# A change to a kernel

A Trainium2 kernel in Tile. Each change is traced through the code before it is run; then its result is given, and at the end why.

## The inputs

From the reference program:

~~~python
D_MODEL = 2048
BATCH = 1
SEQ = 256
DEPTH = 1
GLA_HEADS = 4
GLA_DK = (D_MODEL // 2) // GLA_HEADS
GLA_DV = D_MODEL // GLA_HEADS
GLA_GATE_RANK = 16
GLA_GATE_NORMALIZER = 16.0
GLA_CHUNK = 64
MLA_HEADS = 16
MLA_Q_RANK = D_MODEL // 4
MLA_KV_RANK = 512
MLA_NOPE = 128
MLA_ROPE = 64
MLA_V = 128
ROPE_THETA = 10000.0
Q_BLOCK = 128
FFN_HIDDEN = ((8 * D_MODEL // 3 + 255) // 256) * 256
NORM_EPS = 1e-6
N_MOD = 6
IN_WIDTHS = (GLA_HEADS * GLA_DK, GLA_HEADS * GLA_DK, GLA_HEADS * GLA_DV, GLA_HEADS * GLA_DV,
             GLA_GATE_RANK, MLA_Q_RANK, MLA_KV_RANK, MLA_ROPE, D_MODEL, D_MODEL)
IN_TOTAL = sum(IN_WIDTHS)
DEPTH_2 = 2
HEAD_DIM = 128
RET_HEADS = 6
RET_W = RET_HEADS * HEAD_DIM
RET_CHUNK = 128
DIFF_HEADS = 4
DIFF_QK = HEAD_DIM // 2
DIFF_W = DIFF_HEADS * HEAD_DIM
LRU_W = 768
LRU_BLOCKS = 8
LRU_BW = LRU_W // LRU_BLOCKS
CONV_W = 4
LRU_C = 8.0
D_MIX = RET_W + DIFF_W + LRU_W
D_IN = sum(SPLIT_SIZES)
EPS = 1e-6
_drawn_inputs = setup_inputs
def setup_inputs(seed=0):
    out = dict(first_inputs(seed))
    for name, value in second_inputs(seed + 1).items():
        if name != "x":
            out[name + "_2"] = value
    return out
def setup_inputs(seed=0):
    import zlib
    import numpy as np
    out = dict(_drawn_inputs(seed))
    spreads = {}
    factors = {'norm_mix_g': 5.543,
     'gla_onorm_g': 8.0,
     'mla_q_norm_g': 8.0,
     'mla_kv_norm_g': 8.0,
     'norm_ffn_g': 4.69,
     'lru_ba_2': 49.81,
     'lru_bx_2': 25.188}
    for name, (base, spread) in spreads.items():
        noise = np.random.default_rng([zlib.crc32(name.encode()), seed]).standard_normal(out[name].shape)
        drawn = base * np.exp(spread * noise) if base else spread * noise
        out[name] = __import__('jax').numpy.asarray(drawn.astype(out[name].dtype))
    for name, factor in factors.items():
        out[name] = (out[name] * factor).astype(out[name].dtype)
    return out
~~~

## The kernel

This version passes the check below. Parts that the changes do not touch are left out, as marked.

~~~python
import math
from contextlib import ExitStack
import numpy as np
import concourse.bass as bass
import concourse.tile as tile
from concourse import mybir
from concourse._compat import with_exitstack
F32 = mybir.dt.float32
F32R = mybir.dt.float32r
I32 = mybir.dt.int32
AF = mybir.ActivationFunctionType
ALU = mybir.AluOpType
AX = mybir.AxisListType
PSUM = bass.MemoryType.PSUM
P = 128
S = 256
D = 2048
KT = D // P
NT = S // P
EPS = 1e-6
FFN = 5632
O_Q, O_K, O_V, O_G, O_LAT, O_GA, O_GB = 0, 1024, 2048, 4096, 6144, 7248, 9296
N_LAT = 1104
L_GK, L_CQ, L_CKV, L_KR = 0, 16, 528, 1040
# ... lines 25 to 30 stand in the diff
    ident = np.eye(P, dtype=f)
    i = np.arange(P)
    cmask = np.where(i[None, :] <= i[:, None], 0.0, -1e30).astype(f)
    tri = ((i[:, None] <= i[None, :]) & (i[:, None] // 64 == i[None, :] // 64)).astype(f) / f(16.0)
    jj, ii = i[:, None], i[None, :]
    masks = [((ii // 128 == jj // 128) & (ii // 64 == 1) & (jj // 64 == 0))]
    for g in LEVELS:
        masks.append((ii // (2 * g) == jj // (2 * g)) & (ii // g % 2 == 1) & (jj // g % 2 == 0))
    masks.append(ii == jj)
# ... lines 40 to 45 left out
    rel = (np.arange(S)[None, :] - i[:, None]).astype(np.float64)
    dec = np.where(rel >= 0, np.exp(np.maximum(rel, 0)[None] * lg[:, None, None]), 0.0) * 128.0 ** -0.5
    dec = np.ascontiguousarray(dec.astype(f).transpose(1, 0, 2))
    return {"c_ident": ident, "c_cmask": cmask, "c_tri": tri, "c_gmask": np.ascontiguousarray(gmask),
            "c_inv": inv, "c_decay": dec}
@with_exitstack
def tile_two_blocks(ctx: ExitStack, tc: tile.TileContext, I: dict, out: bass.AP, stop=None):
    nc = tc.nc
    vec, act, pe = nc.vector, nc.scalar, nc.tensor
    pool = lambda name, bufs=1, **k: tc.tile_pool(name=name, bufs=bufs, **k)
# ... lines 56 to 63 stand in the diff
    px = ctx.enter_context(pool("px", 2, space=PSUM))
    def const(name, shape, src):
        t = cp.tile(shape, F32, name=name)
        nc.sync.dma_start(t, src)
        return t
    ident = const("ident", [P, P], I["c_ident"])
    x_in = I["x"][0]
    X = cp.tile([P, NT, D], F32, name="X")
    cs = ExitStack()
    stp = cs.enter_context(pool("stp"))
    stg = stp.tile([P, P], F32, name="stg")
    rows = lambda ap: ap.rearrange("(r p) -> r p", p=P)
    nc.sync.dma_start(stg[0:16], rows(I["c"][0]))
    nc.sync.dma_start(stg[16:32], rows(I["norm_mix_g"][0]))
    nc.sync.dma_start(stg[32:128], rows(I["ada_b"][0]))
    for t in range(NT):
        nc.sync.dma_start(X[:, t], x_in[t * P:(t + 1) * P, :])
    stg2 = stp.tile([64, P], F32, name="stg2")
    nc.sync.dma_start(stg2[0:16], rows(I["norm_ffn_g"][0]))
    for l in range(2):
        nc.sync.dma_start(stg2[16 + 16 * l:32 + 16 * l], rows(I["pre_norm_g_2"][l]))
    nc.sync.dma_start(stg2[48:52], rows(I["mla_q_norm_g"][0]))
    nc.sync.dma_start(stg2[52:56], rows(I["mla_kv_norm_g"][0]))
    nc.sync.dma_start(stg2[56:58], I["diff_subln_g_2"])
    nc.sync.dma_start(stg2[58:62], rows(I["gla_onorm_g"][0]))
    nc.sync.dma_start(stg2[62:64], I["diff_subln_g_2"])
    cmask = const("cmask", [P, P], I["c_cmask"])
    ones = cp.tile([P, P], F32, name="ones")
    vec.memset(ones, 1.0)
    def ptile(pool_, shape, tag):
        return pool_.tile(shape, F32, tag=tag, name=tag)
    def transpose_cols(src, n, w, name):
        ps = ptile(pt, [P, 4, P], "tp")
        pe.transpose(ps[0:w, 0, 0:n], src, ident[0:n, 0:n])
        t = cp.tile([w, n], F32, name=name)
# ... lines 99 to 102 left out
    cs.close()
    cT = cp.tile([P, KT], F32, name="cT")
    act.activation(cT, vc[:, 0:16], AF.Silu)
    g_mix, ada_bT = vc[:, 16:32], vc[:, 32:128]
    g_ffn = vc2[:, 0:16]
# ... lines 108 to 110 left out
    def rstd(ss, n, count, name):
        v = sm.tile([P, n], F32, tag="rs_v" + str(n), name="rs_v")
        y = sm.tile([P, n], F32, tag=name, name=name)
        w = sm.tile([P, n], F32, tag="rs_w" + str(n), name="rs_w")
        vec.tensor_scalar(v, ss, 1.0 / count, EPS, ALU.mult, ALU.add)
        vec.tensor_scalar(y.bitcast(I32), v.bitcast(I32), -0.5, 1597463007.0, ALU.mult, ALU.add)
        for _ in range(3):
            if n == 1:
                vec.tensor_scalar(w, y, y, v, ALU.mult, ALU.mult)
# ... lines 120 to 122 left out
            vec.tensor_scalar(w, w, -0.5, 0.5, ALU.mult, ALU.add)
            if n == 1:
                vec.scalar_tensor_tensor(y, y, w, y, ALU.mult, ALU.add)
# ... lines 126 to 129 left out
    def sumsq(src, dst):
        n = src.shape[-1]
        junk = ev.tile([P, 512], F32, tag="junk", name="junk", bufs=1)
        act.activation(junk[:, 0:n], src, AF.Square, accum_out=dst)
    def row_rstd(ssc, name):
        s = sm.tile([P, 1], F32, tag="ssum", name="ssum")
        vec.reduce_sum(s, ssc, axis=AX.X)
        return rstd(s, 1, D, name)
# ... lines 138 to 157 stand in the diff
            gb = blocks[g0:g0 + group]
            W = [wblock(w, r0, nk, n0, nw) for (_, r0, nk) in gb]
            for t in range(NT):
                sl = slice(t * P, (t + 1) * P)
                for bi, (k0, _, nk) in enumerate(gb):
                    H, L = W[bi]
                    for k in range(nk):
                        first = g0 + bi == 0 and k == 0
                        last = g0 + bi == nb - 1 and k == nk - 1
                        o = ps[t][:, 0:nw]
                        pe.matmul(o, AH[:, k0 + k, sl], L[:, k, 0:nw], start=first, stop=False)
                        pe.matmul(o, AH[:, k0 + k, sl], H[:, k, 0:nw], start=False, stop=False)
# ... lines 170 to 175 stand in the diff
        for q in range(n):
            pe.transpose(ps[:, q], src[:, q * P:(q + 1) * P], ident)
        sl = (slice(None), slice(k0, k0 + n), slice(t * P, (t + 1) * P))
        if gain is None:
            split(AH[sl], AL[sl], ps[:, 0:n])
            return
        tmp = ev.tile([P, 4, P], F32, tag="tT", name="tT", bufs=2)
        for q in range(n):
            if shift is None:
                act.mul(tmp[:, q], ps[:, q], gain[:, q:q + 1])
            else:
                act.activation(tmp[:, q], ps[:, q], AF.Identity, scale=gain[:, q:q + 1], bias=shift[:, q:q + 1])
        split(AH[sl], AL[sl], tmp[:, 0:n])
    def norm_to_T(src, r, A, t, gain, shift=None, width=D):
        for c in range(width // 512):
            xs = ev.tile([P, 512], F32, tag="ev", name="xs")
# ... lines 192 to 236 stand in the diff
        tl = lambda name, dt=F32: tp_.tile([P, NT, P], dt, name=name)
        pos_i = tp_.tile([P, 2, NT], I32, name="pos_i")
        pos_f = tp_.tile([P, 2, NT], F32, name="pos_f")
        nc.sync.dma_start(pos_i[:, 0], I["positions"][0].rearrange("(t p) -> p t", p=P))
        nc.sync.dma_start(pos_i[:, 1], I["positions_2"][0].rearrange("(t p) -> p t", p=P))
        inv = tp_.tile([P, P], F32, name="inv")
        nc.sync.dma_start(inv, I["c_inv"][0].partition_broadcast(P))
        vec.tensor_copy(pos_f, pos_i)
        ang = tl("ang")
        for t in range(NT):
            vec.tensor_scalar(ang[:, t, 0:32], inv[:, 0:32], pos_f[:, 0, t:t + 1], None, ALU.mult)
            vec.tensor_scalar(ang[:, t, 32:128], inv[:, 32:128], pos_f[:, 1, t:t + 1], None, ALU.mult)
        MAGIC = 1.5 * 2.0 ** 23
        TWO_PI = 2.0 * math.pi
        def parts(v, bits):
            res = []
            for b in bits:
                e = math.floor(math.log2(abs(v))) - b + 1
                p_ = float(np.float32(round(v / 2.0 ** e) * 2.0 ** e)) if b < 24 else float(np.float32(v))
                res.append(p_)
# ... lines 257 to 260 left out
        def wrap(v):
            vec.tensor_scalar(tmp, v, 1.0 / TWO_PI, MAGIC, ALU.mult, ALU.add)
            vec.tensor_scalar(tmp, tmp, MAGIC, None, ALU.subtract)
            for p_ in C2PI:
                vec.scalar_tensor_tensor(v, tmp, -p_, v, ALU.mult, ALU.add)
        def rnd(dst, src, q):
            vec.tensor_scalar(dst, src, MAGIC * q, None, ALU.add)
            vec.tensor_scalar(dst, dst, MAGIC * q, None, ALU.subtract)
        def fold(v, q):
# ... lines 270 to 273 left out
            acc = tl("fa%d" % int(math.log2(q)))
            vec.tensor_scalar(kk, kk, 1.0 / q, None, ALU.mult)
            vec.tensor_scalar(acc, kk, ca, None, ALU.mult)
            wrap(acc)
            vec.scalar_tensor_tensor(acc, kk, cb, acc, ALU.mult, ALU.add)
            return acc
# ... lines 280 to 287 left out
        vec.tensor_scalar(tmp, ang, -1.0, None, ALU.mult)
        vec.tensor_tensor(tmp, tmp, ang, ALU.max)
        vec.tensor_scalar(tmp, tmp, -1.0, math.pi / 2, ALU.mult, ALU.add)
        act.activation(trig[:, 0], tmp, AF.Sin)
    def rope(dst, src, t, c0, half, nh, tmp):
        cos = trig[:, 0, t, c0:c0 + half].unsqueeze(1)
        sin = trig[:, 1, t, c0:c0 + half].unsqueeze(1).broadcast_to([P, nh, half])
        s4 = src.rearrange("p (h c f) -> p h c f", c=2, f=half)
        d4 = dst.rearrange("p (h c f) -> p h c f", c=2, f=half)
        t4 = tmp.rearrange("p (h c f) -> p h c f", c=2, f=half)
        for c in range(2):
            vec.tensor_mul(d4[:, :, c], s4[:, :, c], cos.broadcast_to([P, nh, half]))
            vec.tensor_mul(t4[:, :, c], s4[:, :, 1 - c], sin)
# ... lines 301 to 319 stand in the diff
        cqT = (mp.tile([P, 4, S], F32R, name="cqh"), mp.tile([P, 4, S], F32R, name="cql"))
        ckT = (mp.tile([P, 4, S], F32R, name="ckh"), mp.tile([P, 4, S], F32R, name="ckl"))
        krT = mp.tile([P, S], F32, name="krT")
        gkT = cp.tile([17, S], F32, name="gkT")
        vec.memset(gkT, 1.0)
        for t in range(NT):
            for (o0, A, g, nm) in ((L_CQ, cqT, g_lq, "r_cq"), (L_CKV, ckT, g_lkv, "r_ck")):
                ss = sm.tile([P, 1], F32, tag="ss" + nm, name="ss")
                sumsq(lat[:, t, o0:o0 + 512], ss)
                norm_to_T(lat[:, t, o0:o0 + 512], rstd(ss, 1, 512, nm), A, t, g, None, 512)
            kr = ev.tile([P, 512], F32, tag="ev", name="kr")
            rope(kr[:, 0:64], lat[:, t, L_KR:L_KR + 64], t, 0, 32, 1, kr[:, 64:128])
            vec.tensor_copy(kr[:, 64:128], kr[:, 0:64])
            ps = ptile(pt, [P, 4, P], "tp")
            pe.transpose(ps[:, 0], kr[:, 0:128], ident)
            vec.tensor_copy(krT[:, t * P:(t + 1) * P], ps[:, 0])
            ps = ptile(pt, [P, 4, P], "tp")
            pe.transpose(ps[0:16, 0], lat[:, t, 0:16], ident)
            vec.tensor_copy(gkT[0:16, t * P:(t + 1) * P], ps[0:16, 0])
# ... lines 339 to 347 stand in the diff
                qr = ev.tile([P, 256], F32, tag="qr", name="qr", bufs=1)
                act.copy(q[:, 0:384], ps)
                q3 = q[:, 0:384].rearrange("p (h f) -> p h f", h=2)
                s4 = q3[:, :, 128:192].rearrange("p h (c f) -> p h c f", c=2)
                d4 = qr[:, 0:128].rearrange("p (h c f) -> p h c f", h=2, c=2)
                t4 = qr[:, 128:256].rearrange("p (h c f) -> p h c f", h=2, c=2)
# ... lines 354 to 360 left out
                pst = ptile(pt, [P, 4, P], "tp")
                pe.transpose(pst[:, 0], q[:, 0:128], ident)
                pe.transpose(pst[:, 1], q[:, 192:320], ident)
                pe.transpose(pst[:, 2], qr[:, 0:128], ident)
                act.copy(qT[:, :, t * P:(t + 1) * P], pst[:, 0:3])
            def ev_kv(t, ps):
                k = ev.tile([P, 512], F32, tag="ev", name="k")
                p4 = ps.rearrange("p (h c f) -> p h c f", h=2, c=2)
                act.copy(k[:, 0:256].rearrange("p (h f) -> p h f", h=2), p4[:, :, 0])
                act.copy(v[:, t], p4[:, :, 1])
                pst = ptile(pt, [P, 4, P], "tp")
                for hh in range(2):
                    pe.transpose(pst[:, hh], k[:, hh * P:(hh + 1) * P], ident)
                act.copy(kT[:, :, t * P:(t + 1) * P], pst[:, 0:2])
            lin(cqT, wuq, pr * 384, 384, ev_q)
            lin(ckT, wukv, pr * 512, 512, ev_kv)
            return qT, kT, v
        def mla_att(pr, qT, kT, v):
            for hh in range(2):
                ps = ptile(px, [P, 512], "px")
                r64 = slice(hh * 64, hh * 64 + 64)
                segs = ((0, 0, 128), (1, 128, 256))
                for (t, o0, nk) in segs:
                    pe.matmul(ps[:, o0:o0 + nk], qT[:, hh, t * P:(t + 1) * P], kT[:, hh, 0:nk], start=True, stop=False)
                    pe.matmul(ps[:, o0:o0 + nk], qT[r64, 2, t * P:(t + 1) * P], krT[r64, 0:nk], start=False, stop=True)
                dg = ps[:, 0:384].rearrange("p (b f) -> p b f", f=P)[:, 0:3:2]
                vec.tensor_tensor(dg, dg, cmask.unsqueeze(1).broadcast_to([P, 2, P]), ALU.add)
                mx = sm.tile([P, 2], F32, tag="mx", name="mx")
                e = ev.tile([P, 384], F32, tag="e", name="e", bufs=2)
                den = sm.tile([P, 2], F32, tag="den", name="den")
                for (t, o0, nk) in segs:
                    vec.reduce_max(mx[:, t:t + 1], ps[:, o0:o0 + nk], axis=AX.X)
                vec.tensor_scalar(mx, mx, -SC, None, ALU.mult)
                for (t, o0, nk) in segs:
                    act.activation(e[:, o0:o0 + nk], ps[:, o0:o0 + nk], AF.Exp, scale=SC, bias=mx[:, t:t + 1],
                                   accum_out=den[:, t:t + 1])
                vec.reciprocal(den, den)
                for (t, o0, nk) in segs:
                    vec.tensor_scalar(e[:, o0:o0 + nk], e[:, o0:o0 + nk], den[:, t:t + 1], None, ALU.mult)
                pst = ptile(pt, [P, 4, P], "tp")
                for b in range(3):
                    pe.transpose(pst[:, b], e[:, b * P:(b + 1) * P], ident)
                pT = ev.tile([P, 3, P], F32, tag="pT", name="pT", bufs=2)
                vec.tensor_copy(pT, pst[:, 0:3])
                po = ptile(px, [P, 512], "px")
                pe.matmul(po[:, 0:256], v[:, 0, hh], pT[:, 0:2].rearrange("p b f -> p (b f)"), start=True, stop=False)
# ... lines 407 to 412 stand in the diff
            if prev is not None:
                mla_att(pr - 1, *prev)
            prev = cur
# ... lines 416 to 430 stand in the diff
        gp = c2.enter_context(pool("glap"))
        gp2 = c2.enter_context(pool("glap2", 2))
        gmask = gp.tile([P, 8, P], F32, name="gmask")
# ... lines 434 to 442 stand in the diff
            nc.sync.dma_start(gkw[0:16], I["gla_gk_w"][0, :, hc])
            nc.sync.dma_start(gkw[16:17], I["gla_gk_b"][0:1, hc])
            for t in range(NT):
                ps = ptile(px, [P, 512], "px")
                z = ps[:, 0:256]
                pe.matmul(z, gkT[:, t * P:(t + 1) * P], gkw, start=True, stop=True)
                e = ev.tile([P, 384], F32, tag="e", name="ge", bufs=2)[:, 0:256]
                u = ev.tile([P, 512], F32, tag="ev", name="gu")
# ... lines 451 to 453 left out
                vec.tensor_scalar(b, e, 1.0, None, ALU.add)
                act.activation(a, b, AF.Ln)
                vec.scalar_tensor_tensor(b, b, -1.0, e, ALU.add, ALU.subtract)
                vec.tensor_sub(a, b, a)
                vec.scalar_tensor_tensor(la[:, t], z, 0.0, a, ALU.min, ALU.add)
            ps = ptile(px, [P, 512], "px")
            for f in range(2):
                for t in range(NT):
                    pe.matmul(ps[:, f * S + t * P:f * S + (t + 1) * P], la[:, t, f * P:(f + 1) * P], tri,
                              start=True, stop=True)
# ... lines 464 to 471 stand in the diff
                    act.copy(q[:, 0:256], ps)
                    pst = ptile(pt, [P, 4, P], "tp")
                    for f_ in range(2):
                        pe.transpose(pst[:, f_], q[:, f_ * P:(f_ + 1) * P], ident)
                    act.copy(qkT[:, 2 * j:2 * j + 2, t * P:(t + 1) * P], pst[:, 0:2])
                return f
            def ev_v(t, ps):
                act.copy(v[:, t], ps)
            lin(h, w_in, O_Q + hd * 256, 256, ev_qk(0))
            lin(h, w_in, O_K + hd * 256, 256, ev_qk(1))
            lin(h, w_in, O_V + hd * 512, 512, ev_v)
            return qkT, v
        def gla_att(hd, bT, qkT, v):
            att = gp.tile([P, 2, P], F32, tag="att", name="att")
            attx = gp.tile([P, P], F32, tag="attx", name="attx")
            q3, k3 = qkT[:, 0:2], qkT[:, 2:4]
# ... lines 488 to 490 left out
            def fold_level(g):
                d = gp2.tile([P, 2, S], F32, tag="gd", name="gd")
                qk = gp2.tile([P, 2, S], F32, tag="gqk", name="gqk")
                b0, b1 = halves(bT, g)
                d0, d1 = halves(d, g)
                n = b0.shape[1]
                last = b0[:, :, g - 1:g].broadcast_to([P, n, g])
                vec.tensor_sub(d0, last, b0)
# ... lines 499 to 504 left out
                k0, k1 = halves(k3, g)
                o0, o1 = halves(qk, g)
                vec.tensor_mul(o0, k0, d0)
# ... lines 508 to 510 left out
            for m in range(4):
                ps = ptile(px, [P, 512], "px")
                for j in range(2):
# ... lines 514 to 519 left out
                    for t in range(NT):
                        sl = slice(t * P, (t + 1) * P)
# ... lines 522 to 525 left out
                for j in range(2):
# ... lines 527 to 529 left out
                    else:
                        ms = ev.tile([P, 256], F32, tag="qr", name="ms", bufs=1)
# ... lines 532 to 534 left out
            d = gp2.tile([P, 2, S], F32, tag="gd", name="gdx")
            qk = gp2.tile([P, 2, S], F32, tag="gqk", name="gqkx")
            for f in range(2):
# ... lines 538 to 540 left out
                vec.tensor_scalar(d[:, f, 0:64], bT[:, f, 0:64], -1.0, e0, ALU.mult, ALU.add)
                vec.tensor_scalar(d[:, f, 0:64], d[:, f, 0:64], e1, None, ALU.add)
                vec.tensor_scalar(d[:, f, 64:128], bT[:, f, 64:128], -1.0, e1, ALU.mult, ALU.add)
                vec.tensor_copy(d[:, f, 128:192], bT[:, f, 128:192])
                vec.tensor_scalar(d[:, f, 192:256], bT[:, f, 192:256], e2, None, ALU.add)
            act.activation(d, d, AF.Exp)
            vec.tensor_mul(qk[:, :, 0:128], k3[:, :, 0:128], d[:, :, 0:128])
            vec.tensor_mul(qk[:, :, 128:256], q3[:, :, 128:256], d[:, :, 128:256])
            ps = ptile(px, [P, 512], "px")
# ... lines 550 to 556 stand in the diff
                    pe.matmul(ps, attx, v[:, 0], start=True, stop=False)
                pe.matmul(ps, att[:, t], v[:, t], start=t == 0, stop=True)
                ss = sm.tile([P, 1], F32, tag="ssgo%d" % t, name="ss")
                act.copy(o[:, t], ps)
                sumsq(ps, ss)
                r = rstd(ss, 1, 512, "r_go%d" % t)
                vec.tensor_scalar(o[:, t], o[:, t], r, None, ALU.mult)
            return o
        def gla_out(hd, o):
            def ev_g(t, ps):
                s = ev.tile([P, 512], F32, tag="ev", name="gs")
# ... lines 568 to 570 left out
            lin(h, w_in, O_G + hd * 512, 512, ev_g)
        prev = None
        for hd in range(4):
            bT = gla_gate(hd)
            pj = gla_proj(hd)
            o = gla_att(hd, bT, *pj)
            gla_out(hd, o)
    if stop == "gla":
        return
# ... lines 580 to 632 stand in the diff
            a = new_T(op, "o")
            for j in range(nch):
                cn = (n0 + j) * 512
                sg = {}
                def ev_g1(t, ps):
                    s = ev.tile([P, 512], F32, tag="ev", name="fs")
                    act.activation(s, ps, AF.Silu)
                    sg[t] = s
                def ev_u1(t, ps, j=j):
                    vec.tensor_mul(sg[t], sg[t], ps)
# ... lines 643 to 650 stand in the diff
            for n in range(4):
                def ev_d(t, ps, n=n):
                    c = slice(n * 512, (n + 1) * 512)
                    s = ev.tile([P, 512], F32, tag="ev", name="dg")
                    vec.tensor_mul(s, ps, gf[:, c])
                    vec.tensor_add(X[:, t, c], X[:, t, c], s)
                    if last:
                        sumsq(X[:, t, c], ssx[t][:, n:n + 1])
                blocks = [(k, (n0 * 4 + k) * P, 4) for k in range(0, nch * 4, 4)]
                lin(a, w2, n * 512, 512, ev_d, blocks)
            n0 += nch
    if stop == "ffn":
        return dump()
    c_blk.close()
    def row_bcast(pool_, name, src):
        r = pool_.tile([P, D], F32, name=name)
        nc.sync.dma_start(r, src.partition_broadcast(P))
        return r
    with ExitStack() as c2:
        rowp = c2.enter_context(pool("rowp3"))
        fg = row_bcast(rowp, "fg", I["final_norm_g"])
        ssn = [sm.tile([P, 4], F32, tag="ssn%d" % t, name="ssn") for t in range(NT)]
        for t in range(NT):
            r = row_rstd(ssx[t], "r_x%d" % t)
            for c in range(4):
                sl = slice(c * 512, (c + 1) * 512)
                vec.scalar_tensor_tensor(X[:, t, sl], X[:, t, sl], r, fg[:, sl], ALU.mult, ALU.mult)
                sumsq(X[:, t, sl], ssn[t][:, c:c + 1])
        ssx = ssn
    if stop == "final":
        return dump()
    for l in range(2):
        h = new_T(hp, "h")
        for t in range(NT):
            norm_to_T(X[:, t], row_rstd(ssx[t], "r_x%d" % t), h, t, g_pre[l])
        wi, wo = I["w_in_2"][l], I["w_out_2"][l]
        lam_init = 0.8 - 0.6 * math.exp(-0.3 * l)
        with ExitStack() as c1:
            kp = c1.enter_context(pool("kp%d" % l))
            y = kp.tile([P, NT, D], F32, name="y")
            hl, ro, do = y[:, :, 0:768], y[:, :, 768:1536], y[:, :, 1536:2048]
            sub_g = kp.tile([P, 1], F32, name="sub_g")
            vec.tensor_scalar(sub_g, vc2[:, 56 + l:57 + l], 1.0 - lam_init, None, ALU.mult)
            with ExitStack() as c2:
                up = c2.enter_context(pool("up%d" % l))
                rp = c2.enter_context(pool("rp%d" % l))
                rp2 = c2.enter_context(pool("rp2%d" % l, 2))
                st = up.tile([64, 96], F32, name="st")
                r96 = lambda ap: ap.rearrange("(r p) -> r p", p=96)
                for j in range(4):
                    nc.sync.dma_start(st[8 * j:8 * j + 8], r96(I["lru_conv_w_2"][l, j]))
                for j, nm in enumerate(("lru_conv_b_2", "lru_ba_2", "lru_bx_2", "lru_lambda_2")):
                    nc.sync.dma_start(st[32 + 8 * j:40 + 8 * j], r96(I[nm][l]))
                ps = ptile(pt, [P, 4, P], "tp")
                pe.transpose(ps[0:96, 0, 0:64], st, ident[0:64, 0:64])
# ... lines 706 to 709 left out
                vec.tensor_scalar(ls[:, 0], lam, -1.0, None, ALU.mult)
                vec.tensor_tensor(ls[:, 0], ls[:, 0], lam, ALU.min)
                act.activation(ls[:, 1], ls[:, 0], AF.Exp)
                vec.tensor_scalar(ls[:, 2], ls[:, 1], 2.0, None, ALU.add)
# ... lines 714 to 716 left out
                vec.tensor_scalar(ls[:, 4], ls[:, 3], 2.0 / 17, 2.0 / 15, ALU.mult, ALU.add)
                for c_ in (13, 11, 9, 7, 5, 3, 1):
                    vec.tensor_mul(ls[:, 4], ls[:, 4], ls[:, 3])
                    vec.tensor_scalar(ls[:, 4], ls[:, 4], 2.0 / c_, None, ALU.add)
# ... lines 721 to 725 left out
                vec.tensor_scalar(lsp, ls[:, 5], 8.0, None, ALU.mult)
                vec.tensor_scalar(lsn, ls[:, 5], -8.0, None, ALU.mult)
                lxs = hl
                def ev_lx(c):
                    def f(t, ps):
                        act.copy(lxs[:, t, c * 384:(c + 1) * 384], ps)
                    return f
                for c in range(2):
                    lin(h, wi, U_X + c * 384, 384, ev_lx(c))
                def lru(bq):
                    xp = up.tile([96, 4, S + 3], F32, tag="xp", name="xp")
                    xc = up.tile([96, 4, S], F32, tag="xc", name="xc")
                    rr = up.tile([96, 4, S], F32, tag="rr", name="rr")
                    ii = up.tile([96, 4, S], F32, tag="ii", name="ii")
                    wa = up.tile([96, 4, 96], F32, tag="wa", name="wa")
                    wx = up.tile([96, 4, 96], F32, tag="wx", name="wx")
                    bs = slice(bq * 4, bq * 4 + 4)
                    nc.sync.dma_start(wa, I["lru_wa_2"][l, bs].rearrange("b k j -> k b j"))
                    nc.sync.dma_start(wx, I["lru_wx_2"][l, bs].rearrange("b k j -> k b j"))
                    vec.memset(xp[:, :, 0:3], 0.0)
                    for t in range(NT):
                        ps = ptile(pt, [P, 4, P], "tp")
                        for b in range(4):
                            c0 = (bq * 4 + b) * 96
                            pe.transpose(ps[0:96, b], lxs[:, t, c0:c0 + 96], ident)
                        act.copy(xp[:, :, 3 + t * P:3 + (t + 1) * P], ps[0:96])
                    for b in range(4):
                        bb = bq * 4 + b
                        col = lambda j: lc[:, 8 * j + bb:8 * j + bb + 1]
                        vec.tensor_scalar(xc[:, b], xp[:, b, 0:S], col(0), col(4), ALU.mult, ALU.add)
                        for j in range(1, 4):
                            vec.scalar_tensor_tensor(xc[:, b], xp[:, b, j:j + S], col(j), xc[:, b], ALU.mult, ALU.add)
                        for (w_, dst, j) in ((wa, rr, 5), (wx, ii, 6)):
                            ps = ptile(px, [P, 512], "px")
                            pe.matmul(ps[0:96, 0:S], w_[:, b], xc[:, b], start=True, stop=True)
                            act.activation(dst[:, b], ps[0:96, 0:S], AF.Sigmoid, bias=col(j))
# ... lines 762 to 766 left out
                    sq = xp[:, :, 0:S]
                    act.activation(sq, rr, AF.Square)
                    vec.scalar_tensor_tensor(xc, sq, 1.0, xc, ALU.add, ALU.mult)
                    act.activation(xc, xc, AF.Sqrt)
                    vec.tensor_mul(ii, ii, xc)
                    for b in range(4):
                        vec.tensor_tensor_scan(xc[:, b], rr[:, b], ii[:, b], 0.0, ALU.mult, ALU.add)
                    for t in range(NT):
                        ps = ptile(pt, [P, 4, P], "tp")
                        for b in range(4):
                            pe.transpose(ps[:, b, 0:96], xc[:, b, t * P:(t + 1) * P], ident[0:96, 0:96])
                        act.copy(hl[:, t, bq * 384:(bq + 1) * 384].rearrange("p (b f) -> p b f", b=4), ps[:, :, 0:96])
                decay = rp.tile([P, 3, S], F32, name="decay")
                def ret(c):
                    qkT = rp.tile([P, 6, S], F32, tag="qkT", name="rqkT")
                    v = rp.tile([P, NT, 384], F32, tag="v", name="rv")
                    def ev_qk(j):
                        def f(t, ps):
                            q = ev.tile([P, 512], F32, tag="ev", name="rq")
                            tm = ev.tile([P, 384], F32, tag="e", name="rt", bufs=2)
                            rope(q[:, 0:384], ps, t, 32, 64, 3, tm)
                            pst = ptile(pt, [P, 4, P], "tp")
                            for hh in range(3):
                                pe.transpose(pst[:, hh], q[:, hh * P:(hh + 1) * P], ident)
                            act.copy(qkT[:, 3 * j:3 * j + 3, t * P:(t + 1) * P], pst[:, 0:3])
# ... lines 792 to 835 left out
                qkT = rp.tile([P, 2, 4, S], F32, tag="qkT", name="dqkT")
                dv = rp.tile([P, NT, 512], F32, tag="v", name="dv")
                def ev_dqk(j):
                    def f(t, ps):
                        q = ev.tile([P, 512], F32, tag="ev", name="dq")
                        tm = ev.tile([P, 512], F32, tag="ev", name="dt")
                        rope(q, ps, t, 96, 32, 8, tm)
                        pst = ptile(pt, [P, 4, P], "tp")
                        for hh in range(4):
                            pe.transpose(pst[:, hh], q[:, hh * P:(hh + 1) * P], ident)
                        act.copy(qkT[:, j, :, t * P:(t + 1) * P], pst)
# ... lines 847 to 853 left out
                for hh in range(4):
                    es = []
                    den = sm.tile([P, 4], F32, tag="dden", name="dden")
                    for cc in range(2):
# ... lines 858 to 863 left out
                        dg = ps[:, 0:384].rearrange("p (b f) -> p b f", f=P)[:, 0:3:2]
# ... lines 865 to 880 left out
                    pst = ptile(pt, [P, 4, P], "tp")
# ... lines 882 to 897 left out
            with ExitStack() as c2:
                rowp = c2.enter_context(pool("rowp4%d" % l))
                mT = new_T(rowp, "o")
                def ev_gate(o, k0, nk, gain=None):
                    def f(t, ps):
                        s = ev.tile([P, 512], F32, tag="ev", name="gt")[:, 0:nk * P]
                        act.activation(s, ps, AF.Silu)
                        vec.tensor_mul(s, s, o[:, t])
                        to_T(s, mT, k0, t, nk, gain)
# ... lines 907 to 912 left out
                blocks = [(k, k * P, 4) for k in (12, 8, 4, 0)]
# ... lines 914 to 921 left out
                ssx = [sm.tile([P, 4], F32, tag="ssc%d" % t, name="ssx") for t in range(NT)]
# ... lines 923 to 954 left out
~~~

## The check

Each version is built for the chip and then run in the instruction-level simulator with its race detector on. The run must end, and the outputs must be finite and agree with the reference within bounds. A version can fail by a data race, a semaphore race, a deadlock, NaN or inf, wrong values, a read of memory that it has not written, or a refusal by the build. The simulator fills memory that was never written with NaN and refuses most reads of bytes that still belong to an earlier tile. Tile gives a tile its slot at its first write; tiles of one tag take their slots in the order in which the code first writes them, while other ready work may be reordered; a deadlock over slots is found when the kernel is built. The race detector takes semaphore waits and drains, with what follows from them, as order. Queue order serves between TensorE's matmuls and transposes, except in the row-tile case below; on another engine it does not order a compute instruction's write after an earlier compute instruction's read, whatever the distance. It also counts as data races, when nothing orders them, two engines on one PSUM bank and 32-partition quadrant, reads included; two matmuls from different row tiles of one tiling mode into one bank and quadrant; and two Pool instructions in which different Q7 cores both read or both write the same 16 partitions, the cores being counted from each operand's start partition. A wait on an engine's compute instruction covers its earlier compute instructions. Most reads of SBUF or PSUM bytes last written under another tensor's name are refused, padding included.

## Change 1, to the kernel above

~~~diff
--- before.py
+++ after.py
@@ -25,6 +25,8 @@
 R_Q, R_K, R_V, R_G = 0, 768, 1536, 2304
 D_Q, D_K, D_V, D_G = 3072, 3584, 4096, 4608
 U_X, U_G = 5120, 5888
+BK, RB, WB = 2, 4, 6
+AHEAD = 2
 LEVELS = (32, 16, 8, 4, 2, 1)
 def shape_constants():
     f = np.float32
@@ -56,8 +58,8 @@
     outf = out[0]
     cp = ctx.enter_context(pool("cp"))
     sm = ctx.enter_context(pool("sm", 2))
-    rawp = ctx.enter_context(pool("rawp", 2))
-    wp = ctx.enter_context(pool("wp", 4))
+    rawp = ctx.enter_context(pool("rawp", RB))
+    wp = ctx.enter_context(pool("wp", WB))
     ev = ctx.enter_context(pool("ev", 3))
     pm = ctx.enter_context(pool("pm", 4, space=PSUM))
     pt = ctx.enter_context(pool("pt", 2, space=PSUM))
@@ -138,20 +140,23 @@
     def split(H, L, src):
         act.copy(H, src)
         vec.tensor_sub(L, src, H.bitcast(F32))
-    def wload(w, r0, nk, n0, nw):
-        r = rawp.tile([P, 4, 512], F32, tag="raw", name="raw")
+    def wload(w, r0, nk, n0, nw, rp_=None):
+        r = (rp_ or rawp).tile([P, BK, 512], F32, tag="raw", name="raw")
         nc.sync.dma_start(r[:, 0:nk, 0:nw], w[r0:r0 + nk * P, n0:n0 + nw].rearrange("(k p) n -> p k n", p=P))
         return r
     def wblock(w, r0, nk, n0, nw):
         r = wload(w, r0, nk, n0, nw)
-        H = wp.tile([P, 4, 512], F32R, tag="wh", name="wh")
-        L = wp.tile([P, 4, 512], F32R, tag="wl", name="wl")
+        H = wp.tile([P, BK, 512], F32R, tag="wh", name="wh")
+        L = wp.tile([P, BK, 512], F32R, tag="wl", name="wl")
         split(H[:, 0:nk, 0:nw], L[:, 0:nk, 0:nw], r[:, 0:nk, 0:nw])
         return H, L
+    hook = [False]
     def lin(A, w, n0, nw, evac, blocks=None, group=2):
         AH, AL = A
         if blocks is None:
             blocks = [(k, k * P, 4) for k in range(0, AH.shape[1], 4)]
+        blocks = [(k0 + i, r0 + i * P, min(BK, nk - i)) for (k0, r0, nk) in blocks for i in range(0, nk, BK)]
+        group = group * 4 // BK
         ps = [ptile(pm, [P, 512], "pm") for _ in range(NT)]
         nb = len(blocks)
         for g0 in range(0, nb, group):
@@ -170,6 +175,9 @@
                         pe.matmul(o, AL[:, k0 + k, sl], H[:, k, 0:nw], start=False, stop=last)
                 if g0 + group >= nb:
                     evac(t, ps[t][:, 0:nw])
+            if hook[0]:
+                for _ in range((sum(b[2] for b in gb) + 3) // 4):
+                    ada_step()
     def to_T(src, A, k0, t, n=4, gain=None, shift=None):
         AH, AL = A
         ps = ptile(pt, [P, 4, P], "tp")
@@ -192,45 +200,47 @@
             vec.tensor_scalar(xs, src[:, c * 512:(c + 1) * 512], r, None, ALU.mult)
             to_T(xs, A, c * 4, t, 4, gain[:, c * 4:c * 4 + 4], None if shift is None else shift[:, c * 4:c * 4 + 4])
     ada_w = I["ada_w"][0]
-    def ada_acc(pool_, n0):
-        acc = pool_.tile([P, 512], F32, tag="acc", name="acc", bufs=2)
-        for kg in range(4):
-            r = wload(ada_w, kg * 512, 4, n0, 512)
-            for k in range(4):
-                col = cT[:, kg * 4 + k:kg * 4 + k + 1]
+    def ada_steps(ci, n):
+        acc = ap.tile([P, 512], F32, tag="acc", name="acc", bufs=2)
+        for kg in range(KT // BK):
+            r = wload(ada_w, kg * BK * P, BK, ci * D + n * 512, 512, arp[-1])
+            for k in range(BK):
+                col = cT[:, kg * BK + k:kg * BK + k + 1]
                 if kg == 0 and k == 0:
                     vec.tensor_scalar(acc, r[:, k], col, None, ALU.mult)
                 else:
                     vec.scalar_tensor_tensor(acc, r[:, k], col, acc, ALU.mult, ALU.add)
-        return acc
-    def ada_cols(pool_, ci, n, dst):
-        acc = ada_acc(pool_, ci * D + n * 512)
+            if kg < KT // BK - 1:
+                yield
         ps = ptile(px, [P, 512], "px")
         for q in range(4):
             pe.matmul(ps[:, q:q + 1], acc[:, q * P:(q + 1) * P], ones[:, 0:1], start=True, stop=True)
-        vec.tensor_add(dst[:, n * 4:n * 4 + 4], ps[:, 0:4], ada_bT[:, ci * 16 + n * 4:ci * 16 + n * 4 + 4])
-    def ada_row(pool_, ci, n, dst):
-        acc = ada_acc(pool_, ci * D + n * 512)
+        c = slice(n * 4, n * 4 + 4)
+        vec.tensor_add(mod[:, ci, c], ps[:, 0:4], ada_bT[:, ci * 16 + n * 4:ci * 16 + n * 4 + 4])
+        g = {1: g_mix, 4: g_ffn}.get(ci)
+        if g is not None:
+            vec.scalar_tensor_tensor(mod[:, ci, c], mod[:, ci, c], 1.0, g[:, c], ALU.add, ALU.mult)
+        yield
+    arp = [None]
+    def ada_queue(pairs):
+        for ci, n in pairs:
+            yield from ada_steps(ci, n)
+    late = ada_queue([(ci, n) for ci in (2, 4, 3, 5) for n in range(4)])
+    def ada_step():
+        next(late, None)
+    def gate_row(ci, n, dst):
+        dg = ev.tile([P, 4, P], F32, tag="tT", name="dg", bufs=2)
+        for q in range(4):
+            vec.tensor_scalar(dg[:, q], ident, mod[:, ci, n * 4 + q:n * 4 + q + 1], None, ALU.mult)
         ps = ptile(px, [P, 512], "px")
-        pe.matmul(ps, ones, acc, start=True, stop=True)
-        vec.tensor_add(dst[:, n * 512:(n + 1) * 512], ps, dst[:, n * 512:(n + 1) * 512])
-    mod = cp.tile([P, 4, KT], F32, name="mod")
-    with ExitStack() as c2:
-        ap = c2.enter_context(pool("ap"))
-        for n in range(4):
-            ada_cols(ap, 1, n, mod[:, 1])
-            ada_cols(ap, 0, n, mod[:, 0])
-    vec.scalar_tensor_tensor(mod[:, 1], mod[:, 1], 1.0, g_mix, ALU.add, ALU.mult)
+        pe.matmul(ps, ones, dg.rearrange("p q n -> p (q n)"), start=True, stop=True)
+        vec.tensor_copy(dst, ps)
+    mod = cp.tile([P, 6, KT], F32, name="mod")
+    ap = ctx.enter_context(pool("ap"))
     hp = ctx.enter_context(pool("hp"))
     def new_T(pool_, name, kt=KT):
         return (pool_.tile([P, kt, S], F32R, tag=name + "h", name=name + "h"),
                 pool_.tile([P, kt, S], F32R, tag=name + "l", name=name + "l"))
-    h = new_T(hp, "h")
-    for t in range(NT):
-        ssc = sm.tile([P, 4], F32, tag="ssc%d" % t, name="ssc")
-        for c in range(4):
-            sumsq(X[:, t, c * 512:(c + 1) * 512], ssc[:, c:c + 1])
-        norm_to_T(X[:, t], row_rstd(ssc, "r_x%d" % t), h, t, mod[:, 1], mod[:, 0])
     trig = cp.tile([P, 2, NT, P], F32, name="trig")
     with ExitStack() as c2:
         tp_ = c2.enter_context(pool("trigp"))
@@ -301,19 +311,59 @@
         vec.tensor_sub(d4[:, :, 0], d4[:, :, 0], t4[:, :, 0])
         vec.tensor_add(d4[:, :, 1], d4[:, :, 1], t4[:, :, 1])
     w_in = I["w_in"][0]
+    dp = ctx.enter_context(pool("dp", space=bass.MemoryType.DRAM))
+    ga_dram = dp.tile([NT, 4, P, 512], F32, name="ga_dram")
     c_blk = ExitStack()
     op = c_blk.enter_context(pool("op"))
-    dp = ctx.enter_context(pool("dp", space=bass.MemoryType.DRAM))
-    m_dram = dp.tile([NT, 4, P, 512], F32, name="m_dram")
+    h = new_T(hp, "h")
+    xT = op.tile([P, KT, S], F32, tag="oh", name="xT")
+    lat = op.tile([P, NT, N_LAT], F32, tag="ol", name="lat")
+    for t in range(NT):
+        ssc = sm.tile([P, 4], F32, tag="ssc%d" % t, name="ssc")
+        for c in range(4):
+            sumsq(X[:, t, c * 512:(c + 1) * 512], ssc[:, c:c + 1])
+        r = row_rstd(ssc, "r_x%d" % t)
+        for c in range(4):
+            xs = ev.tile([P, 512], F32, tag="ev", name="xs")
+            vec.tensor_scalar(xs, X[:, t, c * 512:(c + 1) * 512], r, None, ALU.mult)
+            ps = ptile(pt, [P, 4, P], "tp")
+            for q in range(4):
+                pe.transpose(ps[:, q], xs[:, q * P:(q + 1) * P], ident)
+            act.copy(xT[:, c * 4:c * 4 + 4, t * P:(t + 1) * P], ps)
+    with ExitStack() as c2:
+        gap = c2.enter_context(pool("gap"))
+        gap2 = c2.enter_context(pool("gap2"))
+        arp.append(c2.enter_context(pool("arp", 3)))
+        ga = gap.tile([P, NT, D], F32, name="ga")
+        cols = [(O_LAT + c * 368, 368, lat, c * 368, 0) for c in range(3)]
+        cols += [(O_GB + c * 512, 512, X, c * 512, 1) for c in range(4)]
+        cols += [(O_GA + c * 512, 512, ga, c * 512, 2) for c in range(4)]
+        ahead = [ada_queue([(1, g), (0, g)]) for g in range(4)] + [iter(())]
+        for g in range(4):
+            for _ in ahead[g]:
+                pass
+            ht = gap2.tile([P, 4, S], F32, tag="ht", name="ht")
+            for k in range(4):
+                kt = g * 4 + k
+                vec.tensor_scalar(ht[:, k], xT[:, kt], mod[:, 1, kt:kt + 1], mod[:, 0, kt:kt + 1], ALU.mult, ALU.add)
+            ks = slice(g * 4, g * 4 + 4)
+            split(h[0][:, ks], h[1][:, ks], ht)
+            for ic, (n0, nw, part, c0, kind) in enumerate(cols):
+                def ev_part(t, ps):
+                    pa = part[:, t, c0:c0 + nw]
+                    if g == 0:
+                        act.copy(pa, ps)
+                        return
+                    vec.tensor_add(pa, ps, pa)
+                    if g == 3 and kind:
+                        act.activation(pa, pa, AF.Sigmoid)
+                        if kind == 2:
+                            nc.sync.dma_start(ga_dram[t, c0 // 512], pa)
+                lin(h, w_in, n0, nw, ev_part, [(g * 4, g * 512, 4)], 1)
+                for _ in range(AHEAD):
+                    next(ahead[g + 1], None)
+        arp.pop()
     oT = new_T(op, "o")
-    Xf = X.rearrange("p t d -> p (t d)")
-    lat = Xf[:, 0:NT * N_LAT].rearrange("p (t d) -> p t d", t=NT)
-    def ev_lat(c):
-        def f(t, ps):
-            act.copy(lat[:, t, c * 368:c * 368 + 368], ps)
-        return f
-    for c in range(3):
-        lin(h, w_in, O_LAT + c * 368, 368, ev_lat(c))
     with ExitStack() as c2:
         mp = c2.enter_context(pool("mlap"))
         mp2 = c2.enter_context(pool("mlap2", 2))
@@ -339,9 +389,8 @@
         wuq, wukv = I["mla_wuq"][0], I["mla_wukv"][0]
         SC = 192.0 ** -0.5
         def mla_proj(pr):
-            b0 = (2208, 0)[pr % 2]
-            qT = Xf[:, b0:b0 + 768].rearrange("p (b s) -> p b s", b=3)
-            kT = Xf[:, b0 + 768:b0 + 1280].rearrange("p (b s) -> p b s", b=2)
+            qT = mp2.tile([P, 3, S], F32, tag="qT", name="qT")
+            kT = mp2.tile([P, 2, S], F32, tag="kT", name="kT")
             v = mp2.tile([P, NT, 2, P], F32, tag="v", name="v")
             def ev_q(t, ps):
                 q = ev.tile([P, 512], F32, tag="ev", name="q")
@@ -407,6 +456,7 @@
                 pe.matmul(po[:, 128:256], v[:, 1, hh], pT[:, 2], start=False, stop=True)
                 kt = pr * 2 + hh
                 split(oT[0][:, kt], oT[1][:, kt], po[:, 0:256])
+        hook[0] = True
         prev = None
         for pr in range(8):
             cur = mla_proj(pr)
@@ -416,15 +466,9 @@
         mla_att(7, *prev)
         mla_wo = I["mla_wo"][0]
         for n in range(4):
-            sg = {}
-            def ev_gb(t, ps):
-                s = ev.tile([P, 512], F32, tag="ev", name="sg")
-                act.activation(s, ps, AF.Sigmoid)
-                sg[t] = s
             def ev_mo(t, ps, n=n):
-                vec.tensor_mul(sg[t], ps, sg[t])
-                nc.sync.dma_start(m_dram[t, n], sg[t])
-            lin(h, w_in, O_GB + n * 512, 512, ev_gb)
+                c = slice(n * 512, (n + 1) * 512)
+                vec.tensor_mul(X[:, t, c], ps, X[:, t, c])
             lin(oT, mla_wo, n * 512, 512, ev_mo)
     oT = new_T(op, "o")
     with ExitStack() as c2:
@@ -434,9 +478,8 @@
         nc.sync.dma_start(gmask, I["c_gmask"])
         tri = gp.tile([P, P], F32, name="tri")
         nc.sync.dma_start(tri, I["c_tri"])
-        xv = lambda i, k: Xf[:, i * 1024:(i + 1) * 1024].rearrange("p (k n) -> p k n", k=k)
         def gla_gate(hd):
-            la = Xf[:, 3072:3584].rearrange("p (t n) -> p t n", t=NT)
+            la = gp.tile([P, NT, 256], F32, tag="la", name="la")
             bT = gp2.tile([P, 2, S], F32, tag="bT", name="bT")
             gkw = gp.tile([17, 256], F32, tag="gkw", name="gkw")
             hc = slice(hd * 256, (hd + 1) * 256)
@@ -464,8 +507,8 @@
             vec.tensor_copy(bT, ps.rearrange("p (f s) -> p f s", f=2))
             return bT
         def gla_proj(hd):
-            qkT = xv(0, 4)
-            v = xv(1, NT)
+            qkT = gp.tile([P, 4, S], F32, tag="qkT", name="qkT")
+            v = gp.tile([P, NT, 512], F32, tag="gv", name="gv")
             def ev_qk(j):
                 def f(t, ps):
                     q = ev.tile([P, 512], F32, tag="ev", name="gq")
@@ -550,7 +593,7 @@
             for f in range(2):
                 pe.matmul(ps[:, 0:P], qk[:, f, 0:P], qk[:, f, P:2 * P], start=f == 0, stop=f == 1)
             vec.tensor_scalar(attx, ps[:, 0:P], 1.0 / 16.0, None, ALU.mult)
-            o = xv(2, NT)
+            o = gp.tile([P, NT, 512], F32, tag="go", name="go")
             for t in range(NT):
                 ps = ptile(px, [P, 512], "px")
                 if t == 1:
@@ -580,53 +623,43 @@
     gla_wo, w_out = I["gla_wo"][0], I["w_out"][0]
     with ExitStack() as c2:
         rowp = c2.enter_context(pool("rowp"))
-        gm = rowp.tile([P, D], F32, name="gm")
-        nc.sync.dma_start(gm, I["ada_b"][0, 2 * D:3 * D].partition_broadcast(P))
-        for n in range(4):
-            ada_row(rowp, 2, n, gm)
-        sga = X
-        for n in range(4):
-            def ev_ga(t, ps, n=n):
-                act.activation(sga[:, t, n * 512:(n + 1) * 512], ps, AF.Sigmoid)
-            lin(h, w_in, O_GA + n * 512, 512, ev_ga)
         mT = new_T(hp, "h")
         for n in range(4):
             def ev_go(t, ps, n=n):
                 c = slice(n * 512, (n + 1) * 512)
                 s = ev.tile([P, 512], F32, tag="ev", name="mg")
-                mr = rowp.tile([P, 512], F32, tag="xr", name="mr", bufs=2)
-                nc.sync.dma_start(mr, m_dram[t, n])
-                vec.tensor_mul(s, ps, sga[:, t, c])
-                vec.tensor_add(s, s, mr)
+                gr = rowp.tile([P, 512], F32, tag="xr", name="gr", bufs=2)
+                nc.sync.dma_start(gr, ga_dram[t, n])
+                vec.tensor_mul(s, ps, gr)
+                vec.tensor_add(s, s, X[:, t, c])
                 to_T(s, mT, n * 4, t)
             lin(oT, gla_wo, n * 512, 512, ev_go)
         ssx = [sm.tile([P, 4], F32, tag="ssc%d" % t, name="ssx") for t in range(NT)]
         for n in range(4):
-            def ev_wo(t, ps, n=n):
+            gm = rowp.tile([P, 512], F32, tag="gm", name="gm", bufs=2)
+            gate_row(2, n, gm)
+            def ev_wo(t, ps, n=n, gm=gm):
                 c = slice(n * 512, (n + 1) * 512)
                 xr = rowp.tile([P, 512], F32, tag="xr", name="xr", bufs=2)
                 nc.sync.dma_start(xr, x_in[t * P:(t + 1) * P, c])
                 s = ev.tile([P, 512], F32, tag="ev", name="yg")
-                vec.tensor_mul(s, ps, gm[:, c])
+                vec.tensor_mul(s, ps, gm)
                 vec.tensor_add(X[:, t, c], s, xr)
                 sumsq(X[:, t, c], ssx[t][:, n:n + 1])
             lin(mT, w_out, n * 512, 512, ev_wo)
-            ada_cols(rowp, 4, n, mod[:, 3])
-            ada_cols(rowp, 3, n, mod[:, 2])
-    vec.scalar_tensor_tensor(mod[:, 3], mod[:, 3], 1.0, g_ffn, ALU.add, ALU.mult)
     def dump():
         for t in range(NT):
             nc.sync.dma_start(outf[t * P:(t + 1) * P, :], X[:, t])
+        c_blk.close()
     if stop == "mix":
         return dump()
     h = new_T(hp, "h")
     for t in range(NT):
-        norm_to_T(X[:, t], row_rstd(ssx[t], "r_x%d" % t), h, t, mod[:, 3], mod[:, 2])
+        norm_to_T(X[:, t], row_rstd(ssx[t], "r_x%d" % t), h, t, mod[:, 4], mod[:, 3])
     w1, w2 = I["ffn_w_in"][0], I["ffn_w_down"][0]
     with ExitStack() as c2:
         rowp = c2.enter_context(pool("rowp2"))
         gf = rowp.tile([P, D], F32, name="gf")
-        nc.sync.dma_start(gf, I["ada_b"][0, 5 * D:6 * D].partition_broadcast(P))
         n0 = 0
         thirds = (4, 4, 3)
         for ti, nch in enumerate(thirds):
@@ -643,8 +676,11 @@
                     to_T(sg[t], a, j * 4, t)
                 lin(h, w1, cn, 512, ev_g1)
                 lin(h, w1, FFN + cn, 512, ev_u1)
-                if ti == 0:
-                    ada_row(rowp, 5, j, gf)
+            if ti == 0:
+                for _ in late:
+                    pass
+                for n in range(4):
+                    gate_row(5, n, gf[:, n * 512:(n + 1) * 512])
             last = ti == len(thirds) - 1
             if last:
                 ssx = [sm.tile([P, 4], F32, tag="ssc%d" % t, name="ssx") for t in range(NT)]
~~~

### Trace

1. Hunks in order.
- Constants BK=2, RB=4, WB=6 and AHEAD=2 are added.
- `rawp` and `wp` get those buffer counts, and raw/wh/wl tiles become [P,2,512].
- `lin` re-cuts its blocks and gains a hook that calls `ada_step`.
- The modulation code becomes generators (tags acc, raw, px), plus `gate_row` (tags tT, px). `mod` grows to 6 rows and `ap` stays open.
- The first normalization moves, writing xT (tag oh), lat (tag ol), h in four K-groups, the gates in X and `ga`, and `ga_dram`.
- MLA qT/kT move from X to `mp2`, and GLA la/qkT/gv/go move to `gp`.
- The mixing stage reads `ga_dram` and X. The gates gm and gf come from `gate_row`. The FFN norm uses mod rows 4 and 3.

2. Block cutting. A (k0, r0, 4) block becomes (k0, r0, 2) and (k0+2, r0+256, 2). `group = group * 4 // BK` turns 2 into 4 and 1 into 2, so a group still covers eight or four K-tiles. With 16 K-tiles nb=8: g0=0 sets `first` at bi=0,k=0, and g0=4 sets `last` at bi=3,k=1. For `[(g * 4, g * 512, 4)]` nb=2 and there is one group. The down-projection order (12,8,4,0) becomes 12,14,10 and so on only within pairs: 12,14,8,10,4,6,0,2. Flags and rows agree.

3. Could the weight slots deadlock? A group holds four wh and four wl out of six, and raw is consumed by `split` at once. No evacuation takes a wh, wl or rawp slot, and the next group's loads need only the earlier group's matmuls. There is no cycle.

4. `ada_steps`: KT//BK=8 trips. Seven yield early, and the eighth makes the column matmuls, the add and the last yield, so a pair takes 8 `next` calls. Ranges: ci=5,n=3 reads ada_bT columns 92..95 of 96, and ada_w columns 11776..12287. `vec.tensor_add` has one PSUM input. The four start=True column matmuls share a bank, but none accumulates, so clearing bits does no harm (the Trainium skill's PSUM page says bits, not data, are cleared). Rows 1 and 4 get `(m+1)*g`, now per slice, with the values as before.

5. Is mod written before it is read? For g=0, `for _ in ahead[g]` drains (1,0) and (0,0), giving columns 0..3 of rows 1 and 0. During g, 11 column groups × 2 = 22 calls exceed the 16 needed for g+1, and the drain at the loop top covers any rest. `ahead[4]` is an empty iterator. The reads `mod[:, 1, kt]` for kt=4g..4g+3 match.

6. The late queue has 16 pairs × 8 = 128 calls, in ci order 2,4,3,5. MLA: 16 lins with 4 K-tiles give (4+3)//4=1 each, so 16. The `mla_wo` lins have two groups of 8 K-tiles, 2 each: 4 per lin, 16 in total, running sum 32. GLA: 4 heads × 4 lins × 4 = 64, sum 96. `gla_wo`: 16, sum 112. `gate_row(2, n)` needs 32, and rows 4 and 3 need 96: both are met. Row 5 is finished by `for _ in late` at the latest. After `arp.pop()` the list is [None], so `rp_ or rawp` gives rawp.

7. Can an `ada_step` inside `lin` block a px slot? It runs after the t loop of a group. `mla_att`, `gla_gate` and `gla_att` call no `lin`, so no px tile is left half used across it. acc has two slots, and each is dead after its column matmuls. No cycle follows.

8. `gate_row`: dg[p,q,j] is ident[p,j]·mod[p,n*4+q]. With ones as the stationary operand every output row is mod[j,n*4+q], which is feature (n*4+q)*128+j. That is the layout the column matmuls give, ada_b included. All 512 columns of dg are written first. Values agree.

9. Shared tags. xT and oT share oh; lat and oT share ol. `oT = new_T(op, "o")` is called before the last lat reads. Does oT take the slot too early? A slot is given at first write, which is the `split` in `mla_att`, after the r_cq/r_ck, kr and gkT reads in code. All 16 kt of oT are written (pr*2+hh) before `lin(oT, mla_wo...)`. That closes it.

10. X: all four slices of both t are read into xT in code before the g=0 copies write `O_GB` parts. g=1..3 add, and g=3 applies Sigmoid. `ev_mo` multiplies in place, `ev_go` adds X, and only later does `ev_wo` overwrite it. lat receives 3×368=1104 columns. ga goes to `ga_dram[t, c0 // 512]` and returns by `gr` under the same tile, so Tile tracks store and load. Bytes and names agree.

11. MLA qT/kT have two slots with pr and pr-1 live; pr-2 is finished. The GLA single-slot tiles are consumed by `gla_out` before the next head's projections write. Slot order is consistent.

12. Space. Against the old kernel: wp 65536→49152, rawp stays 16384, ap adds 4096, mod adds 128, so the base falls by 12160. Phase sizes:
- MLA: 21504 before, 17408+14336=31744 now.
- Gate phase: 16384+4096+12288=32768.
- GLA: 4096+512+2048+1024+4096+4096+4096+1024+512=21504, plus 6144×2=12288, so 33792.

The largest, GLA, is 33792-12160=21632 over the old base, against the old MLA's 21504: 128 bytes more. In absolute terms for GLA: cp 22208, ev 19456, raw 16384, wp 49152, ap 4096, hp and op 65536, making 176832; plus 33792 is 210624. The 20 visible sm tags at 64 bytes add 1280: 211904. Against about 208 KiB, about 900 remain, less unseen small tags. The left-out lines decide the last few hundred bytes; the printed ones fit.

13. Operand rules: `tensor_scalar` with two fp32 pointer scalars from mod is legal, no GpSimd operand touches PSUM, and PSUM stays at 4+2+2=8 banks.

14. Weighing: no step found an unordered access or an unwritten read. The riskiest new access is lat under tag ol beside oT, closed by the slot being given at oT's first write in `split`. The residual doubt is the tight SBUF total in the GLA phase. The forecast is that the version passes.

Verdict before the run: it passes the check (chance of passing: 80 in 100).

### Result

The version passed the check.

## Why change 1 passed

A near version read memory that it had not written, or went out of bounds:

~~~text
RuntimeError: Attempt to read data for sbuf tensor mod_115 (id: 15) accessed memory that's uninitialized
~~~

From that version to this one:

~~~diff
--- before.py
+++ after.py
@@ -27,5 +27,5 @@
 U_X, U_G = 5120, 5888
 BK, RB, WB = 2, 4, 6
-AHEAD = 3
+AHEAD = 2
 LEVELS = (32, 16, 8, 4, 2, 1)
 def shape_constants():
@@ -223,5 +223,8 @@
         yield
     arp = [None]
-    late = (0 for ci in (2, 4, 3, 5) for n in range(4) for _ in ada_steps(ci, n))
+    def ada_queue(pairs):
+        for ci, n in pairs:
+            yield from ada_steps(ci, n)
+    late = ada_queue([(ci, n) for ci in (2, 4, 3, 5) for n in range(4)])
     def ada_step():
         next(late, None)
@@ -336,5 +339,5 @@
         cols += [(O_GB + c * 512, 512, X, c * 512, 1) for c in range(4)]
         cols += [(O_GA + c * 512, 512, ga, c * 512, 2) for c in range(4)]
-        ahead = [(0 for ci in (1, 0) for _ in ada_steps(ci, g)) for g in range(4)] + [iter(())]
+        ahead = [ada_queue([(1, g), (0, g)]) for g in range(4)] + [iter(())]
         for g in range(4):
             for _ in ahead[g]:
~~~

The place most easily broken was the order of modulation writes before the reads `mod[:, 1, kt:kt + 1], mod[:, 0, kt:kt + 1]` in each K-group. What holds it is `ahead = [ada_queue([(1, g), (0, g)]) for g in range(4)] + [iter(())]`. The argument list is built while the comprehension stands at that g, so each queue carries its own pairs. The drain `for _ in ahead[g]` then makes sure that columns 4g to 4g+3 of rows 1 and 0 are filled before `ht` is formed.

The near version wrote `(0 for ci in (1, 0) for _ in ada_steps(ci, g)) for g in range(4)`. By Python's rule for closures, seen in the code, only the outermost iterable `(1, 0)` is evaluated at once; `ada_steps(ci, g)` looks g up when the generator runs. By then the comprehension has ended and g is 3 for all four queues. The first drain writes columns 12 to 15, and group 0 reads columns 0 to 3. The message reports an uninitialized read of `mod_115`; it names no column, so the first one, `mod[:, 1, 0:1]`, is only likely. In `late`, ci and n are the generator's own loop variables, so the old form there had no such fault.

On a chip. No chip run of this version is shown, and a pass in the simulator leaves that open.

The trace in hindsight. The forecast was right. Step 5 decided it: it names the pairs (1,0) and (0,0) and the columns correctly, but asserts them without showing that g is bound when the list is built.

Step 2, "The down-projection order (12,8,4,0)": the FFN down-projection uses `range(0, nch * 4, 4)`; (12, 8, 4, 0) stands in the second model's gate section. Its "12,14,10" is also wrong; the order is 12,14,8,10,4,6,0,2, as that step then says.

Step 11, "single-slot tiles are consumed by `gla_out`": that is true of go; la is consumed in `gla_gate`, and qkT and gv in `gla_att`.

The result settles step 12's doubt, whose last few hundred bytes rested on left-out lines: the build found space.

To carry over. When a kernel's emission is spread over Python generators made in a comprehension, check when each loop variable is evaluated: an argument list passed to a generator function fixes it, while an inner generator expression that runs after the comprehension has ended reads its last value, except in the outermost iterable, which is evaluated at once. Then list which slices each drain writes before the first read.
